# Convolution and retention mixer layer followed by top-4 mixture-of-experts feed-forward

A Trainium2 kernel in raw Bass, and a series of changes to it. Each change is traced through the code, then its result is given.

SP streams weight chunks into a 12-slot `ring`, and TensorE multiplies them into eight PSUM banks whose turns outside the expert loop are counted by `filled` and `emptied`. After the mixer and the router, every engine runs a loop over rounds of 64 slots and, inside it, over 16 expert pairs; SP's round 0 is written out before its loop. In each pair Pool copies the pair's routing columns into `rgc`, VectorE builds the selection matrices `P` and `Pg`, and TensorE gathers tokens, applies the two expert layers and scatters the results back, while ScalarE and VectorE empty the banks. Most working buffers are views into one `arena`, so bytes are reused across phases. All order between engines, and most order between dependent instructions of one engine, comes from semaphore counts written out by hand.

## The inputs

The reference program's inputs, by name, type and shape:

~~~text
x_prompt: float32 [1, 256, 1024]
x_sample: float32 [8, 1, 1024]
state_conv: float32 [1, 8, 2, 1024]
state_ret: float32 [1, 8, 4, 256, 512]
norm1: float32 [1, 1024]
w_in: float32 [1, 1024, 11264]
conv_w: float32 [1, 3, 1024]
w_a: float32 [1, 1024, 1024]
w_b: float32 [1, 2048, 1024]
w_o: float32 [1, 1024, 1024]
norm2: float32 [1, 1024]
w_router: float32 [1, 1024, 32]
b_router: float32 [1, 32]
w_e1: float32 [1, 32, 1024, 2048]
b_e1: float32 [1, 32, 2048]
w_e2: float32 [1, 32, 1024, 1024]
b_e2: float32 [1, 32, 1024]
norm_f: float32 [1024]
~~~

## The kernel

This version passes the check below. Parts that the changes do not touch are left out, as marked.

~~~python
import concourse.bass as bass
from concourse import mybir
from contextlib import ExitStack
import numpy as np
F32 = mybir.dt.float32
I32 = mybir.dt.int32
ALU = mybir.AluOpType
ACT = mybir.ActivationFunctionType
AX = mybir.AxisListType
D = 1024
LP = 256
NS = 8
T = LP + NS
TT = 3
ROWS = (128, 128, NS)
KD = D // 128
H = 4
DK = D // H
DV = 2 * DK
NV = DV // 128
PAST = 2048
E = 32
TOP = 4
SLOTS = 64
PAIRS = E // 2
MAX_ROUNDS = -(-T // SLOTS)
ALPHA = 1.702
LIMIT = 7.0
EPS = 1e-5
NOT_ROUTED = 4096.0
RING = 12
CH = 2048
MIXER_CHUNKS = 5 * RING
PAIR_CHUNKS = 2 * RING
COUNTED = PAIR_CHUNKS - 4
C_COS, C_SIN, C_COSK, C_SINK = 0, T, 2 * T, 3 * T
C_MASK = 4 * T
C_ID = C_MASK + H * LP
C_TRI = C_ID + 128
C_KDEC = C_TRI + 128
C_SLOT = C_KDEC + 2 * H
C_THR = C_SLOT + SLOTS
N_CONST = C_THR + MAX_ROUNDS
W_CB, W_CC, W_CH, W_Q, W_K, W_V, W_G, W_GA, W_GB = (0, 1024, 2048, 3072, 4096, 5120, 7168, 9216, 10240)
R_STATE, R_CONV, R_NORM, N_PAR = 0, 2 * NS, 2 * NS + 3, 2 * NS + 4
def gamma(h):
    return 1.0 - 2.0 ** (-5 - h)
# ... lines 48 to 71 left out
    def use(name, bank):
        count[bank] += 1
        plan[name] = (bank, count[bank])
    def proj(name, n=4):
        for j in range(n):
            use((name, j), j)
# ... lines 78 to 123 left out
def build(nc, a, o):
    plan, uses = bank_plan()
    ctx = ExitStack()
    with ctx:
        def sb(name, shape, dt=F32):
            return ctx.enter_context(nc.sbuf_tensor(name, shape, dt))
        def sem(name):
            return ctx.enter_context(nc.semaphore(name))
        ring = sb("ring", [128, RING, CH])
        hx = sb("hx", [128, TT, D])
        cst = sb("cst", [128, N_CONST])
        par = sb("par", [128, KD, N_PAR])
        ones = sb("ones", [128, 128])
        stat = sb("stat", [128, 16])
        router = sb("router", [128, KD, E])
        router_b = sb("router_b", [128, E])
        rg = sb("rg", [128, 2, TT, E])
        rgc = sb("rgc", [128, 2, TT, 2])
        small = sb("small", [128, 12, E])
        rounds_i = sb("rounds_i", [128, 1], I32)
        arena = sb("arena", [128, 21700])
        def view(at, *dims):
            n = int(np.prod(dims))
            assert at + n <= 21700
            v = arena[:, at:at + n]
            if len(dims) == 2:
                v = v.rearrange("p (a b) -> p a b", a=dims[0])
            if len(dims) == 3:
                v = v.rearrange("p (a b c) -> p a b c", a=dims[0], b=dims[1])
            return v
        squares_out = view(8704, TT, D)
        xnT = view(0, KD, T)
        xsT = view(2112, KD, 32)
        rT = view(2368, H * NV, T)
        xn = view(2368, TT, D)
        prow = view(15100, 1024)
        sg = view(6592, 2, 4, T)
        qT = view(8704, 4, T)
        kT = view(9760, 4, T)
        rot = view(10816, 4, T)
        v_sb = view(11872, 2, DV)
        vs_sb = view(12896, 128)
# ... lines 166 to 172 left out
        S = [view(17480 + 1024 * n, 2, DV) for n in range(3)]
        vb = [view(20552 + 512 * n, DV) for n in range(2)]
        cc = view(8704, 4, T)
        U = view(9760, 4, T + 2)
# ... lines 177 to 184 left out
        P = view(6208, TT * 2, SLOTS)
# ... lines 186 to 200 left out
        psum = [ctx.enter_context(nc.psum_tensor(f"bank{n}", [128, 512], F32)) for n in range(8)]
        cos, sin = cst[:, C_COS:C_COS + T], cst[:, C_SIN:C_SIN + T]
        cosk, sink = cst[:, C_COSK:C_COSK + T], cst[:, C_SINK:C_SINK + T]
        ident = cst[:, C_ID:C_ID + 128]
        tri = cst[:, C_TRI:C_TRI + 128]
        slot_no = cst[:, C_SLOT:C_SLOT + SLOTS]
        def mask(h, n):
            return cst[:, C_MASK + h * LP:C_MASK + h * LP + n]
        v_dram = nc.dram_tensor("v_decode", (H, NS, DV), F32, kind="Internal").ap()
        chunk = [sem(f"chunk{n}") for n in range(RING)]
        chunk_used = sem("chunk_used")
        filled = [sem(f"filled{n}") for n in range(8)]
        emptied = [sem(f"emptied{n}") for n in range(8)]
        x_in, cst_in, prow_in, row0_out = sem("x_in"), sem("cst_in"), sem("prow_in"), sem("row0_out")
        const_set = sem("const_set")
        sumsq, mean1, root1, xn_ready = sem("sumsq"), sem("mean1"), sem("root1"), sem("xn_ready")
        xsT_ready = sem("xsT_ready")
        dve, act = sem("dve"), sem("act")
        qk_ready = sem("qk_ready")
        vs_out = [sem("vs_out0"), sem("vs_out1")]
        gate_sig, st_out = sem("gate_sig"), sem("st_out")
# ... lines 222 to 232 left out
        selected, routed, rounds_ready, gT_ready = sem("selected"), sem("routed"), sem("rounds_ready"), sem("gT_ready")
        cols_ready, pick_ready, P_ready = sem("cols_ready"), sem("pick_ready"), sem("P_ready")
        gathered, xg_lo, xg_hi = sem("gathered"), sem("xg_lo"), sem("xg_hi")
        pg_turned, pgT_ready = sem("pg_turned"), sem("pgT_ready")
        up_done, g_clip, u_clip, sig_ready, ug_ready, act_ready = (sem("up_done"), sem("g_clip"), sem("u_clip"),
                                                                   sem("sig_ready"), sem("ug_ready"), sem("act_ready"))
# ... lines 239 to 242 left out
        def fill(pe, name):
            bank, n = plan[name]
            if n > 1:
                pe.wait_ge(emptied[bank], n - 1)
            return psum[bank]
        def fills(ins, name):
            ins.then_inc(filled[plan[name][0]], 1)
        def read(eng, name):
            bank, n = plan[name]
            eng.wait_ge(filled[bank], n)
            return psum[bank]
        def empties(ins, name):
            ins.then_inc(emptied[plan[name][0]], 1)
        w_in = a["w_in"][0]
        def cols(w, c):
            return [w[512 * n:512 * (n + 1), c:c + 512].rearrange("(k p) n -> p k n", p=128) for n in range(2)]
        def mixer_chunks():
            def group(w, c, last):
                return [(x, last) for x in cols(w, c)]
# ... lines 262 to 281 left out
        def _(sp):
            sp.dma_start(hx[:, 0:2, :], a["x_prompt"][0].rearrange("(t p) d -> p t d", p=128)).then_inc(x_in, 16)
            sp.dma_start(hx[0:NS, 2, :], a["x_sample"][:, 0, :]).then_inc(x_in, 16)
            sp.dma_start(cst[:, :], a["tables"]).then_inc(cst_in, 16)
            mixer = list(mixer_chunks())
            assert len(mixer) == MIXER_CHUNKS
            def slot_free(n):
                bank, use = plan[mixer[n][1]]
                sp.wait_ge(filled[bank], use)
            for n, (src, _) in enumerate(mixer):
                if n >= RING:
                    slot_free(n - RING)
                sp.dma_start(ring[:, n % RING, :].rearrange("p (k n) -> p k n", k=4), src).then_inc(chunk[n % RING], 16)
            def pair_order():
                return [(True, e, k) for e in range(2) for k in range(8)] + [(False, e, k) for e in range(2) for k in range(4)]
            def used(it, n):
                w1, e, k = pair_order()[n]
                if k == (7 if w1 else 3):
                    sp.wait_ge(up_done if w1 else down_done, 2 * it + (e + 1))
                else:
                    before = 7 * e + k if w1 else 14 + 3 * e + k
                    sp.wait_ge(chunk_used, COUNTED * it + (before + 1))
            def load_pair(it, pair, first=False):
                for n, (w1, e, k) in enumerate(pair_order()):
                    dst = ring[:, n % RING, :]
                    if w1:
                        src = w1_rows[bass.ds(2 * pair + e, 1), k].rearrange("e p n -> p (e n)")
                    else:
                        src = w2_rows[bass.ds(2 * pair + e, 1), k].rearrange("e p two n -> p (e two) n")
                        dst = dst.rearrange("p (two n) -> p two n", two=2)
                    if n >= RING:
                        used(it, n - RING)
                    elif first:
                        slot_free(MIXER_CHUNKS - RING + n)
                    else:
                        used(it - 1, n + RING)
                    sp.dma_start(dst, src).then_inc(chunk[n % RING], 16)
            load_pair(0, 0, first=True)
            with sp.Fori(1, PAIRS) as pair:
                load_pair(pair, pair)
            sp.wait_ge(rounds_ready, 1)
            rounds = sp.value_load(rounds_i[0:1, 0:1], min_val=1, max_val=MAX_ROUNDS)
            with sp.If(rounds > 1):
                with sp.Fori(1, rounds) as r:
                    with sp.Fori(0, PAIRS) as pair:
                        load_pair(r * PAIRS + pair, pair)
            for t in range(TT):
                sp.wait_ge(y_scaled, t + 1)
                dst = o["y_prompt"][0, 128 * t:128 * (t + 1), :] if t < 2 else o["y_sample"][:, 0, :]
                sp.dma_start(dst, hx[0:ROWS[t], t, :]).then_inc(y_out, 16)
            sp.wait_ge(y_out, 16 * TT)
        @block.gpsimd
        def _(pool):
            pool.memset(ones[:, :], 1.0).then_inc(const_set, 1)
            pool.memset(rg[:, 0, :, :], -NOT_ROUTED).then_inc(const_set, 1)
            pool.memset(rg[:, 1, :, :], 0.0).then_inc(const_set, 1)
            pool.memset(qsm[:, :, :, :], 0.0).then_inc(const_set, 1)
            pool.memset(xsT[:, :, :], 0.0).then_inc(const_set, 1)
            pool.memset(stat[:, :], 1.0).then_inc(const_set, 1)
            src = a["state_ret"][0]
            total = H * NS
            def load(n):
                h, b = divmod(n, NS)
                if n >= 3:
                    pool.wait_ge(S_out[n % 3], 16 * (n // 3))
                    was_h, was_b = divmod(n - 3, NS)
                    if was_b == NS - 1:
                        pool.wait_ge(filled[5], plan[("rs", was_h)][1])
                    else:
                        pool.wait_ge(S_read, (NS - 1) * was_h + was_b + 1)
                pool.dma_start(S[n % 3], src[b, h].rearrange("(k p) v -> p k v", p=128)).then_inc(S_in[n % 3], 16)
            def load_v(n):
                h, b = divmod(n, NS)
                if b == 0:
                    pool.wait_ge(vs_out[h % 2], 64 * (h // 2 + 1))
                if n >= 2:
                    pool.wait_ge(S_new, n - 1)
                pool.dma_start(vb[n % 2], v_dram[h, b:b + 1, :].to_broadcast([128, DV])).then_inc(vb_in[n % 2], 16)
            for n in range(3):
                load(n)
# ... lines 362 to 380 left out
            pool.dma_start(b2[0:E, :], a["b_e2"][0]).then_inc(late_in, 16)
            pool.dma_start(n2b[:, :], a["norm2"][0:1, :].to_broadcast([128, D])).then_inc(late_in, 16)
            pool.dma_start(nfb[:, :], a["norm_f"].rearrange("(o n) -> o n", o=1).to_broadcast([128, D])).then_inc(late_in, 16)
            pool.wait_ge(routed, 1)
            pool.wait_ge(rounds_ready, 1)
            rounds = pool.value_load(rounds_i[0:1, 0:1], min_val=1, max_val=MAX_ROUNDS)
            with pool.Fori(0, rounds) as r:
                with pool.Fori(0, PAIRS) as pair:
                    it = r * PAIRS + pair
                    e = 2 * pair
                    pool.wait_ge(P_ready, 2 * it)
                    pool.tensor_copy(rgc[:, :, :, :], rg[:, :, :, bass.ds(e, 2)]).then_inc(cols_ready, 1)
                    pool.wait_ge(up_done, 2 * it)
                    pool.tensor_copy(pick[:, :, :],
                                     cst[:, bass.ds(e + C_ID, 2)].rearrange("p (e o) -> p e o", o=1)
                                     .to_broadcast([128, 2, SLOTS])).then_inc(pick_ready, 1)
                pool.wait_ge(cols_ready, PAIRS * (r + 1))
                pool.tensor_tensor(rg[:, 0, :, :], rg[:, 0, :, :],
                                   cst[:, C_THR + 1:C_THR + 2].rearrange("p (a o) -> p a o", a=1).to_broadcast([128, TT, E]),
                                   ALU.subtract).then_inc(round_done, 1)
                pool.wait_ge(round_done, r + 1)
        @block.scalar
        def _(ac):
            ac.dma_start(prow[R_STATE:R_STATE + 2 * NS, :], a["state_conv"][0].rearrange("b w d -> (b w) d")).then_inc(prow_in, 16)
            ac.dma_start(prow[R_CONV:R_CONV + 3, :], a["conv_w"][0]).then_inc(prow_in, 16)
            ac.dma_start(prow[R_NORM:R_NORM + 1, :], a["norm1"]).then_inc(prow_in, 16)
            ac.dma_start(router[:, :, :], a["w_router"][0].rearrange("(k p) e -> p k e", p=128)).then_inc(prow_in, 16)
            ac.dma_start(router_b[:, :], a["b_router"].to_broadcast([128, E])).then_inc(prow_in, 16)
            ac.dma_start(o["conv_sample"][0, :, 0, :], a["state_conv"][0, :, 1, :]).then_inc(row0_out, 16)
            ac.wait_ge(x_in, 32)
            ac.wait_ge(const_set, 6)
            for t, n in enumerate(ROWS):
                ac.activation(squares_out[0:n, t, :], hx[0:n, t, :], ACT.Square, accum_out=stat[0:n, t:t + 1]).then_inc(sumsq, 1)
            ac.wait_ge(mean1, 1)
            ac.activation(stat[:, 6:9], stat[:, 3:6], ACT.Sqrt).then_inc(root1, 1)
            ac.wait_ge(emptied[4], plan["par"][1])
            for k in range(1, KD, 2):
                name = (f"xT{k // 4}", k % 4)
                ins = ac.activation(xnT[:, k, :], read(ac, name)[:, 0:T], ACT.Copy, scale=par[:, k, R_NORM:R_NORM + 1])
                empties(ins, name)
            def norm_head(h):
                ac.wait_ge(emptied[4], plan[("rsT", h)][1])
                for g in range(2):
                    ac.wait_ge(emptied[6 + g], plan[("out", h, g)][1])
                if h >= 1:
                    ac.wait_ge(filled[5], plan[("ss", h - 1)][1])
                ac.activation(sq[:, :, :], rT[:, NV * h:NV * (h + 1), :], ACT.Square).then_inc(sq_ready, 1)
                bank = read(ac, ("ss", h))
                if h >= 1:
                    ac.wait_ge(rT_ready, h)
                ins = ac.activation(rinv[:, :], bank[:, 0:T], ACT.Sqrt, scale=1.0 / DV, bias=stat[:, 15:16])
                empties(ins, ("ss", h))
            def decode_scale(h):
                for b in range(NS):
                    n = NS * h + b
                    ac.wait_ge(S_in[n % 3], 16 * (n // 3 + 1))
                    ac.activation(S[n % 3], S[n % 3], ACT.Copy, scale=gamma(h)).then_inc(S_scaled, 1)
# ... lines 438 to 494 left out
            for g in range(2):
# ... lines 496 to 499 left out
                ins = ac.activation(ctok[0:NS + 2, 512 * g:512 * (g + 1)], bank[0:NS + 2, :], ACT.Copy)
                empties(ins, f"ct{g}")
            ac.wait_ge(emptied[4], plan["ct0"][1])
            ac.wait_ge(emptied[5], plan["ct1"][1])
            ac.dma_start(o["conv_prompt"][0, 0], ctok[0:2, :]).then_inc(ctok_out, 16)
            ac.dma_start(o["conv_sample"][0, :, 1, :], ctok[2:2 + NS, :]).then_inc(ctok_out, 16)
            for name, dst in (("ga", merged), ("gb", gbs)):
                for g in range(2):
                    for j in range(4):
                        use = ((name, g), j)
                        bank = read(ac, use)
                        if name == "ga" and g == 0 and j == 0:
                            ac.wait_ge(rT_ready, H)
                        if name == "gb" and g == 0 and j == 0:
                            ac.wait_ge(filled[3], plan[(("wa", 1), 3)][1])
                        ins = ac.activation(dst[:, 4 * g + j, :], bank[:, 0:T], ACT.Sigmoid)
                        empties(ins, use)
            for t, n in enumerate(ROWS):
                for c in range(2):
                    ac.wait_ge(emptied[2 * t + c], plan[("wo", t, c)][1])
                ac.activation(squares_out[0:n, t, :], hx[0:n, t, :], ACT.Square,
                              accum_out=stat[0:n, t:t + 1]).then_inc(sumsq2, 1)
            ac.wait_ge(mean2, 1)
            ac.activation(stat[:, 6:9], stat[:, 3:6], ACT.Sqrt).then_inc(root2, 1)
            for t, n in enumerate(ROWS):
                ac.wait_ge(neg_max, t + 1)
                ac.activation(small[0:n, 8 + t, :], small[0:n, t, :], ACT.Exp, bias=stat[0:n, 9 + t:10 + t]).then_inc(gate_exp, 1)
            ac.wait_ge(rounds_ready, 1)
            rounds = ac.value_load(rounds_i[0:1, 0:1], min_val=1, max_val=MAX_ROUNDS)
            with ac.Fori(0, rounds) as r:
                with ac.Fori(0, PAIRS) as pair:
                    it = r * PAIRS + pair
                    ac.wait_ge(gathered, 2 * it + 1)
                    ac.activation(xgT[:, 0:4, :], psum[6][:, :].rearrange("p (k s) -> p k s", k=4), ACT.Copy).then_inc(xg_lo, 1)
                    ac.wait_ge(pg_turned, it + 1)
                    ac.activation(pgT[:, :], psum[5][:, 0:T], ACT.Copy).then_inc(pgT_ready, 1)
                    for e in range(2):
                        ac.wait_ge(g_clip, 2 * it + e + 1)
                        ac.activation(sig[:, e, :], gcl[:, e, :], ACT.Sigmoid, scale=ALPHA).then_inc(sig_ready, 1)
                    for e in range(2):
                        ac.wait_ge(act_turned, 2 * it + e + 1)
                        ac.activation(actT[:, e, :], psum[5][:, :], ACT.Copy).then_inc(actT_ready, 1)
            for t, n in enumerate(ROWS):
                if t == 0:
                    ac.wait_ge(added, 6 * PAIRS * rounds)
                ac.activation(squares_out[0:n, t, :], hx[0:n, t, :], ACT.Square,
                              accum_out=stat[0:n, t:t + 1]).then_inc(sumsq3, 1)
            ac.wait_ge(mean3, 1)
            ac.activation(stat[:, 6:9], stat[:, 3:6], ACT.Sqrt).then_inc(root3, 1)
            ac.wait_ge(row0_out, 16)
            ac.wait_ge(st_out, 16 * H)
        @block.vector
        def _(v):
            steps = [0]
            def own(ins):
                steps[0] += 1
                ins.then_inc(dve, 1)
            def settle():
                v.wait_ge(dve, steps[0])
            def mean_to(src, dst, out_sem):
                v.tensor_scalar(dst, src, 1.0 / D, EPS, ALU.mult, ALU.add).then_inc(out_sem, 1)
            empties(v.tensor_copy(par[:, :, :], read(v, "par")[:, 0:KD * N_PAR].rearrange("p (k n) -> p k n", k=KD)), "par")
            v.wait_ge(const_set, 6)
            own(v.memset(stat[:, 15:16], EPS))
            v.wait_ge(sumsq, 3)
            mean_to(stat[:, 0:3], stat[:, 3:6], mean1)
            v.wait_ge(root1, 1)
            own(v.reciprocal(stat[:, 9:12], stat[:, 6:9]))
            settle()
            for t, n in enumerate(ROWS):
                v.tensor_scalar(xn[0:n, t, :], hx[0:n, t, :], stat[0:n, 9 + t:10 + t], None, ALU.mult).then_inc(xn_ready, 1)
            v.wait_ge(emptied[4], plan["par"][1])
            for k in range(0, KD, 2):
                name = (f"xT{k // 4}", k % 4)
                ins = v.tensor_scalar(xnT[:, k, :], read(v, name)[:, 0:T], par[:, k, R_NORM:R_NORM + 1], None, ALU.mult)
                empties(ins, name)
            for j in range(4):
                v.wait_ge(emptied[j], plan[("xT1", j)][1])
            v.tensor_copy(xsT[:, :, 0:NS], xnT[:, :, LP:T]).then_inc(xsT_ready, 1)
            def rotate(name, dst, cs, sn):
                for n in range(2):
                    a0, a1 = ((name, 2 * n), (name, 2 * n + 1))
                    x1, x2 = read(v, a0)[:, 0:T], read(v, a1)[:, 0:T]
                    own(v.tensor_tensor(rot[:, 0, :], x1, cs, ALU.mult))
                    own(v.tensor_tensor(rot[:, 1, :], x2, sn, ALU.mult))
                    ins = v.tensor_tensor(rot[:, 2, :], x1, sn, ALU.mult)
                    empties(ins, a0)
                    ins = v.tensor_tensor(rot[:, 3, :], x2, cs, ALU.mult)
                    empties(ins, a1)
                    settle()
                    v.wait_ge(emptied[2 * n], plan[a0][1])
                    v.wait_ge(emptied[2 * n + 1], plan[a1][1])
                    v.tensor_tensor(dst[:, 2 * n, :], rot[:, 0, :], rot[:, 1, :], ALU.subtract).then_inc(qk_ready, 1)
                    v.tensor_tensor(dst[:, 2 * n + 1, :], rot[:, 2, :], rot[:, 3, :], ALU.add).then_inc(qk_ready, 1)
                    v.wait_ge(qk_ready, qk[0] + 2)
                    qk[0] += 2
            qk = [0]
            def decode(h):
                for b in range(NS):
# ... lines 599 to 603 left out
                    v.scalar_tensor_tensor(S[n % 3][:, 1, :], vb[n % 2], ks[:, h % 2, NS + b:NS + b + 1],
                                           S[n % 3][:, 1, :], ALU.mult, ALU.add).then_inc(S_new, 1)
                ins = v.tensor_copy(rs_t[:, :], read(v, ("rs", h))[:, 0:128])
                empties(ins, ("rs", h))
# ... lines 608 to 611 left out
            def finish_head(h):
                v.wait_ge(emptied[5], plan[("ss", h)][1])
                own(v.reciprocal(rinv[:, :], rinv[:, :]))
                settle()
                for j in range(NV):
                    own(v.tensor_tensor(sg[:, h % 2, j, :], sg[:, h % 2, j, :], rinv[:, :], ALU.mult))
                settle()
                for j in range(NV):
                    ins = v.tensor_tensor(rT[:, NV * h + j, :], rT[:, NV * h + j, :], sg[:, h % 2, j, :], ALU.mult)
                ins.then_inc(rT_ready, 1)
# ... lines 622 to 667 left out
                def tap(j, i):
                    return par[:, 4 * g + j, R_CONV + i:R_CONV + i + 1]
# ... lines 670 to 740 left out
            def top(t, i):
                return small[0:ROWS[t], 3, 8 * t + i:8 * t + i + 1]
            for t, n in enumerate(ROWS):
                v.tensor_scalar(stat[0:n, 9 + t:10 + t], top(t, 0), -1.0, None, ALU.mult).then_inc(neg_max, 1)
            for t, n in enumerate(ROWS):
                gt, eq, ceq = small[0:n, 4, :], small[0:n, 5, :], small[0:n, 6, :]
# ... lines 747 to 757 left out
                settle()
                v.tensor_tensor(rg[0:n, 1, t, :], gt, ceq, ALU.add).then_inc(selected, 1)
                v.wait_ge(selected, t + 1)
            bank = read(v, "rank")
# ... lines 762 to 789 left out
            v.wait_ge(routed, 1)
            ins = v.tensor_copy(gT[0:E, :], read(v, "gT")[0:E, 0:T])
            ins.then_inc(gT_ready, 1)
            for t, n in enumerate(ROWS):
                for c in range(2):
                    name = ("b2", t, c)
                    bank = read(v, name)
                    ins = v.tensor_tensor(hx[0:n, t, 512 * c:512 * (c + 1)], hx[0:n, t, 512 * c:512 * (c + 1)],
                                          bank[0:n, :], ALU.add)
                    empties(ins, name)
            for b in range(4):
                v.wait_ge(emptied[b], uses[b])
            v.wait_ge(rounds_ready, 1)
            rounds = v.value_load(rounds_i[0:1, 0:1], min_val=1, max_val=MAX_ROUNDS)
            slots = slot_no.rearrange("p (o s) -> p o s", o=1).to_broadcast([128, 2 * TT, SLOTS])
            def per_slot(n):
                return rgc[:, n, :, :].rearrange("p t (e o) -> p (t e) o", o=1).to_broadcast([128, 2 * TT, SLOTS])
            with v.Fori(0, rounds) as r:
                with v.Fori(0, PAIRS) as pair:
                    it = r * PAIRS + pair
                    v.wait_ge(cols_ready, it + 1)
                    v.wait_ge(pg_turned, it)
                    v.tensor_tensor(P, slots, per_slot(0), ALU.is_equal).then_inc(P_ready, 1)
                    v.wait_ge(P_ready, 2 * it + 1)
                    v.tensor_tensor(Pg, P, per_slot(1), ALU.mult).then_inc(P_ready, 1)
                    v.wait_ge(gathered, 2 * it + 2)
                    v.tensor_copy(xgT[:, 4:8, :], psum[7][:, :].rearrange("p (k s) -> p k s", k=4)).then_inc(xg_hi, 1)
                    for e in range(2):
                        v.wait_ge(up_done, 2 * it + e + 1)
                        v.tensor_scalar(gcl[:, e, :], psum[2 * e][:, :], LIMIT, None, ALU.min).then_inc(g_clip, 1)
                        v.tensor_scalar(ucl[:, e, :], psum[2 * e + 1][:, :], LIMIT, -LIMIT, ALU.min, ALU.max).then_inc(u_clip, 1)
                        v.wait_ge(g_clip, 2 * it + e + 1)
                        v.wait_ge(u_clip, 2 * it + e + 1)
                        v.scalar_tensor_tensor(ucl[:, e, :], ucl[:, e, :], 1.0, gcl[:, e, :], ALU.add, ALU.mult)\
                            .then_inc(ug_ready, 1)
                        v.wait_ge(ug_ready, 2 * it + e + 1)
                        v.wait_ge(sig_ready, 2 * it + e + 1)
                        v.tensor_tensor(acts[:, e, :], ucl[:, e, :], sig[:, e, :], ALU.mult).then_inc(act_ready, 1)
                    for e in range(2):
                        v.wait_ge(down_done, 2 * it + e + 1)
                        v.tensor_copy(ysb[SLOTS * e:SLOTS * (e + 1), 0:512], psum[4][0:64, :]).then_inc(y_ready, 1)
                        v.tensor_copy(ysb[SLOTS * e:SLOTS * (e + 1), 512:1024], psum[4][64:128, :]).then_inc(y_ready, 1)
                    for t, n in enumerate(ROWS):
                        for c in range(2):
                            v.wait_ge(combined, 6 * it + 2 * t + c + 1)
                            v.tensor_tensor(hx[0:n, t, 512 * c:512 * (c + 1)], hx[0:n, t, 512 * c:512 * (c + 1)],
                                            psum[6 + c][0:n, :], ALU.add).then_inc(added, 1)
                    v.wait_ge(added, 6 * (it + 1))
            v.wait_ge(sumsq3, 3)
            mean_to(stat[:, 0:3], stat[:, 3:6], mean3)
            v.wait_ge(root3, 1)
            own(v.reciprocal(stat[:, 9:12], stat[:, 6:9]))
            settle()
            for t, n in enumerate(ROWS):
                v.scalar_tensor_tensor(hx[0:n, t, :], hx[0:n, t, :], stat[0:n, 9 + t:10 + t], nfb[0:n, :],
                                       ALU.mult, ALU.mult).then_inc(y_scaled, 1)
        @block.tensor
        def _(pe):
            at = [0]
            def chunk_ready(n):
                pe.wait_ge(chunk[n % RING], 16 * (n // RING + 1))
            def weight(n, k):
                return ring[:, n % RING, 512 * k:512 * (k + 1)]
            def project(name, rhs, groups=1):
                first = at[0]
                at[0] += 2 * groups
                for j in range(4):
                    bank = fill(pe, (name, j))
                    for k in range(KD * groups):
                        n = first + k // 4
                        if j == 0 and k % 4 == 0:
                            chunk_ready(n)
                        ins = pe.matmul(bank[:, 0:T], weight(n, k % 4)[:, 128 * j:128 * (j + 1)], rhs[:, k, :],
                                        start=k == 0, stop=k == KD * groups - 1)
                    fills(ins, (name, j))
            pe.wait_ge(cst_in, 16)
            pe.wait_ge(prow_in, 80)
            bank = fill(pe, "par")
            for k in range(KD):
                ins = pe.transpose(bank[:, N_PAR * k:N_PAR * (k + 1)], prow[0:N_PAR, 128 * k:128 * (k + 1)],
                                   ident[0:N_PAR, 0:N_PAR])
            fills(ins, "par")
# ... lines 872 to 896 left out
            def squares(h):
                bank = fill(pe, ("ss", h))
                pe.wait_ge(sq_ready, h + 1)
                for j in range(NV):
                    ins = pe.matmul(bank[:, 0:T], ones[:, :], sq[:, j, :], start=j == 0, stop=j == NV - 1)
                fills(ins, ("ss", h))
# ... lines 903 to 1031 left out
            for t, n in enumerate(ROWS):
                ins = pe.transpose(bank[0:E, 128 * t:128 * t + n], rg[0:n, 1, t, :], ident[0:n, 0:n])
            fills(ins, "gT")
            pe.wait_ge(gT_ready, 1)
# ... lines 1036 to 1044 left out
            pe.wait_ge(rounds_ready, 1)
            rounds = pe.value_load(rounds_at, min_val=1, max_val=MAX_ROUNDS)
            uses_before = MIXER_CHUNKS // RING
            with pe.Fori(0, rounds) as r:
                with pe.Fori(0, PAIRS) as pair:
                    it = r * PAIRS + pair
                    def slot_ready(n):
                        pe.wait_ge(chunk[n % RING], 32 * it + 16 * (uses_before + n // RING + 1))
                    pe.wait_ge(P_ready, 2 * it + 2)
                    pe.wait_ge(added, 6 * it)
                    for half in range(2):
                        for k in range(4 * half, 4 * half + 4):
                            for t, n in enumerate(ROWS):
                                ins = pe.matmul(psum[6 + half][:, 128 * (k % 4):128 * (k % 4 + 1)],
                                                xn2[0:n, t, 128 * k:128 * (k + 1)],
                                                P[0:n, 2 * t:2 * t + 2, :],
                                                start=t == 0, stop=t == TT - 1)
                        ins.then_inc(gathered, 1)
                    pe.wait_ge(actT_ready, 2 * it)
                    for t, n in enumerate(ROWS):
                        ins = pe.transpose(psum[5][:, 128 * t:128 * t + n],
                                           Pg[0:n, 2 * t:2 * t + 2, :].rearrange("p e s -> p (e s)"), ident[0:n, 0:n])
                    ins.then_inc(pg_turned, 1)
                    pe.wait_ge(pick_ready, it + 1)
                    for e in range(2):
# ... lines 1070 to 1072 left out
                        for k in range(-1, KD):
                            if k >= 0:
                                slot_ready(KD * e + k)
                            for q in range(2):
                                for half in range(2):
                                    out = psum[2 * e + q][64 * half:64 * (half + 1), :]
                                    c = D * q + 512 * half
                                    if k < 0:
                                        pe.matmul(out, pick[:, e, :], b1[:, c:c + 512], start=True, stop=False)
                                    else:
                                        ins = pe.matmul(out, xgT[:, k, 64 * e:64 * (e + 1)],
                                                        ring[:, (KD * e + k) % RING, c:c + 512], start=False, stop=k == KD - 1)
                            if k >= 0:
                                ins.then_inc(up_done if k == KD - 1 else chunk_used, 1)
                    for e in range(2):
                        pe.wait_ge(act_ready, 2 * it + e + 1)
                        if e == 0:
                            pe.wait_ge(pgT_ready, it + 1)
                        else:
                            pe.wait_ge(actT_ready, 2 * it + e)
                        for k in range(4):
                            ins = pe.transpose(psum[5][:, 128 * k:128 * (k + 1)], acts[:, e, 128 * k:128 * (k + 1)], ident)
                        ins.then_inc(act_turned, 1)
                        pe.wait_ge(actT_ready, 2 * it + e + 1)
                        pe.wait_ge(y_ready, 4 * it + 2 * e)
                        for f in range(KD):
                            n = 2 * KD + 4 * e + f // 2
                            if f % 2 == 0:
                                slot_ready(n)
                            lhs = actT[:, e, 128 * (f % 4) + 64 * (f // 4):128 * (f % 4) + 64 * (f // 4) + 64]
                            for half in range(2):
                                c = D * (f % 2) + 512 * half
                                ins = pe.matmul(psum[4][64 * half:64 * (half + 1), :], lhs, ring[:, n % RING, c:c + 512],
                                                start=f == 0, stop=f == KD - 1)
                            if f % 2 == 1:
                                ins.then_inc(down_done if f == KD - 1 else chunk_used, 1)
                    pe.wait_ge(y_ready, 4 * it + 4)
                    for t, n in enumerate(ROWS):
                        for c in range(2):
                            if t:
                                pe.wait_ge(added, 6 * it + 2 * t + c - 1)
                            pe.matmul(psum[6 + c][0:n, :], pgT[:, 128 * t:128 * t + n], ysb[:, 512 * c:512 * (c + 1)],
                                      start=True, stop=True).then_inc(combined, 1)
INPUTS = ["x_prompt", "x_sample", "state_conv", "state_ret", "norm1", "w_in", "conv_w", "w_a", "w_b", "w_o", "norm2",
          "w_router", "b_router", "w_e1", "b_e1", "w_e2", "b_e2", "norm_f"]
OUTPUTS = [("y_prompt", (1, LP, D)), ("y_sample", (NS, 1, D)), ("conv_prompt", (1, 1, 2, D)),
           ("ret_prompt", (1, 1, H, DK, DV)), ("conv_sample", (1, NS, 2, D)), ("ret_sample", (1, NS, H, DK, DV))]
def kernel(**inputs):
    import concourse.bacc as bacc
    from concourse.bass_utils import run_bass_kernel_spmd
    nc = bacc.Bacc("TRN2", target_bir_lowering=False, num_devices=1)
    arrays = {name: np.ascontiguousarray(inputs[name]) for name in INPUTS}
    arrays["tables"] = shape_constants()
    a = {n: nc.dram_tensor(f"in_{n}", x.shape, F32, kind="ExternalInput").ap() for n, x in arrays.items()}
    o = {n: nc.dram_tensor(f"out_{n}", s, F32, kind="ExternalOutput").ap() for n, s in OUTPUTS}
    build(nc, a, o)
    r = run_bass_kernel_spmd(nc, [{f"in_{n}": x for n, x in arrays.items()}], core_ids=[0])
    return tuple(r.results[0][f"out_{n}"] for n, _ in OUTPUTS)
~~~

## The check

Each version is built for the chip and then run in the instruction-level simulator with its race detector on. The run must end, and the outputs must be finite and agree with the reference within bounds. A version can fail by a data race (a PSUM bank conflict among them), a semaphore race, a deadlock, NaN or inf, wrong values, a read of memory that it has not written, or a refusal by the build. The simulator fills memory that was never written with NaN and refuses most reads of bytes that still belong to an earlier tile.

## Change 1, to the kernel above

~~~diff
--- before.py
+++ after.py
@@ -395,9 +395,7 @@
                                      cst[:, bass.ds(e + C_ID, 2)].rearrange("p (e o) -> p e o", o=1)
                                      .to_broadcast([128, 2, SLOTS])).then_inc(pick_ready, 1)
                 pool.wait_ge(cols_ready, PAIRS * (r + 1))
-                pool.tensor_tensor(rg[:, 0, :, :], rg[:, 0, :, :],
-                                   cst[:, C_THR + 1:C_THR + 2].rearrange("p (a o) -> p a o", a=1).to_broadcast([128, TT, E]),
-                                   ALU.subtract).then_inc(round_done, 1)
+                pool.tensor_scalar(rg[:, 0, :, :], rg[:, 0, :, :], -float(SLOTS), None, ALU.add).then_inc(round_done, 1)
                 pool.wait_ge(round_done, r + 1)
         @block.scalar
         def _(ac):
~~~

At the end of each round, Pool now lowers `rg[:, 0, :, :]` by adding the immediate `-float(SLOTS)` with `tensor_scalar`, where it subtracted a broadcast column of `cst` with `tensor_tensor`. Two things are to be checked: whether the column at `C_THR + 1` holds `SLOTS` in every partition, and whether the in-place update stays ordered by `cols_ready` and `round_done` against the copies into `rgc`.

`MAX_ROUNDS = -(-T // SLOTS)` is 5 for 264 tokens and 64 slots. VectorE builds `P` by comparing `per_slot(0)`, the copy of plane `rg[:, 0]`, with the 64 columns of `slot_no`. Each round serves one window of 64, so the plane has to drop by 64 between rounds. `-float(SLOTS)` is -64.0 in every partition, whatever the table column holds. Adding -64.0 to small whole numbers is exact in fp32, and entries left at `-NOT_ROUTED` move from -4096 to no lower than -4416, further from any slot.

Each of the 16 copies in a round increments `cols_ready` once, so `pool.wait_ge(cols_ready, PAIRS * (r + 1))` passes only when every read of `rg` in rounds 0 to r is done. The update uses one access pattern for input and output, increments `round_done` once, and Pool waits for `r + 1` before the next round's first copy. That wait is the one that the Trainium skill's GPSIMD Engine Reference asks for when a Pool instruction reads partitions that a different core wrote in the preceding one, so it is enough here, where each core reads back its own partitions. VectorE's loop reads `rgc`, not `rg`. Both orders are kept.

Verdict: it passes the check.

Result: the version passed the check.

## Change 2, to the kernel above

~~~diff
--- before.py
+++ after.py
@@ -542,7 +542,7 @@
             for t, n in enumerate(ROWS):
                 if t == 0:
                     ac.wait_ge(added, 6 * PAIRS * rounds)
-                ac.activation(squares_out[0:n, t, :], hx[0:n, t, :], ACT.Square,
+                ac.activation(acts[0:n, :, :].rearrange("p a b -> p (a b)"), hx[0:n, t, :], ACT.Square,
                               accum_out=stat[0:n, t:t + 1]).then_inc(sumsq3, 1)
             ac.wait_ge(mean3, 1)
             ac.activation(stat[:, 6:9], stat[:, 3:6], ACT.Sqrt).then_inc(root3, 1)
~~~

The final `ACT.Square` pass writes its elementwise output, for each of the three row groups, into `acts` in place of `squares_out`. Two things are to be checked: whether every transpose that reads `acts` has finished once `added` reaches `6 * PAIRS * rounds`, and whether three successive writes to the same bytes of `acts` are ordered as the race detector requires.

TensorE issues the transposes of `acts[:, e, 128 * k:128 * (k + 1)]` ahead of the pair's six combine matmuls, each of which carries `.then_inc(combined, 1)`. The Trainium skill (TensorE: Matmul & The Clock Gate) states that matmuls start and complete in program order, and a transpose is a matmul. VectorE adds once per step of `combined`, so `added` gains 6 per pair and reaches `6 * PAIRS * rounds` only after the last transpose. The first place holds.

`squares_out[0:n, t, :]` gave each row group its own 1024 columns. `acts[0:n, :, :].rearrange("p a b -> p (a b)")` does not contain `t`: groups 0 and 1 write the same 1024 columns on 128 partitions, and group 2 writes them on 8. The loop's only wait stands under `if t == 0`. Each pass increments `sumsq3`, but ScalarE does not wait for it between passes.

The write for `t` = 1 therefore starts with no proof that the write for `t` = 0 has ended, which is a data race. A chip would lose nothing: VectorE goes on to read the sums in `stat`, one column per group, and not these squares.

Verdict: it fails with a data race.

Result: the version failed with a data race.

~~~text
RaceCondition: Single-core race (core 0)
WRITE(arena) without proper synchronization with prior op WRITE(arena) which is Activation instruction #258, but this WRITE is only synchronized with Activation instructions through #257.
Prior Instruction I-1349 : ACT Activation wait:S[added]>=R[Activation_tmp_1346] out=[dt.float32@arena_set+10440:[[21700, 128], [1, 1024]], dt.float32@stat_set:[[16, 128], [1, 1]]] in=[dt.float32@hx_set:[[3072, 128], [1, 1024]], 0, 1, 0] func=ActivationFunctionType.Square  update:S[sumsq3]++1
Current Instruction I-1350 : ACT Activation out=[dt.float32@arena_set+10440:[[21700, 128], [1, 1024]], dt.float32@stat_set+1:[[16, 128], [1, 1]]] in=[dt.float32@hx_set+1024:[[3072, 128], [1, 1024]], 0, 1, 0] func=ActivationFunctionType.Square  update:S[sumsq3]++1
~~~

## Change 3, on top of change 1

~~~diff
--- before.py
+++ after.py
@@ -151,11 +151,11 @@
             if len(dims) == 3:
                 v = v.rearrange("p (a b c) -> p a b c", a=dims[0], b=dims[1])
             return v
-        squares_out = view(8704, TT, D)
         xnT = view(0, KD, T)
         xsT = view(2112, KD, 32)
         rT = view(2368, H * NV, T)
         xn = view(2368, TT, D)
+        junk = view(2368 + 3072, 1024)
         prow = view(15100, 1024)
         sg = view(6592, 2, 4, T)
         qT = view(8704, 4, T)
@@ -212,7 +212,7 @@
         filled = [sem(f"filled{n}") for n in range(8)]
         emptied = [sem(f"emptied{n}") for n in range(8)]
         x_in, cst_in, prow_in, row0_out = sem("x_in"), sem("cst_in"), sem("prow_in"), sem("row0_out")
-        const_set = sem("const_set")
+        const_set, par_T = sem("const_set"), sem("par_T")
         sumsq, mean1, root1, xn_ready = sem("sumsq"), sem("mean1"), sem("root1"), sem("xn_ready")
         xsT_ready = sem("xsT_ready")
         dve, act = sem("dve"), sem("act")
@@ -408,10 +408,10 @@
             ac.wait_ge(x_in, 32)
             ac.wait_ge(const_set, 6)
             for t, n in enumerate(ROWS):
-                ac.activation(squares_out[0:n, t, :], hx[0:n, t, :], ACT.Square, accum_out=stat[0:n, t:t + 1]).then_inc(sumsq, 1)
+                ac.activation(junk[0:n, :], hx[0:n, t, :], ACT.Square, accum_out=stat[0:n, t:t + 1]).then_inc(sumsq, 1)
             ac.wait_ge(mean1, 1)
             ac.activation(stat[:, 6:9], stat[:, 3:6], ACT.Sqrt).then_inc(root1, 1)
-            ac.wait_ge(emptied[4], plan["par"][1])
+            ac.wait_ge(par_T, 1)
             for k in range(1, KD, 2):
                 name = (f"xT{k // 4}", k % 4)
                 ins = ac.activation(xnT[:, k, :], read(ac, name)[:, 0:T], ACT.Copy, scale=par[:, k, R_NORM:R_NORM + 1])
@@ -515,7 +515,7 @@
             for t, n in enumerate(ROWS):
                 for c in range(2):
                     ac.wait_ge(emptied[2 * t + c], plan[("wo", t, c)][1])
-                ac.activation(squares_out[0:n, t, :], hx[0:n, t, :], ACT.Square,
+                ac.activation(acts[0:n, :, :].rearrange("p a b -> p (a b)"), hx[0:n, t, :], ACT.Square,
                               accum_out=stat[0:n, t:t + 1]).then_inc(sumsq2, 1)
             ac.wait_ge(mean2, 1)
             ac.activation(stat[:, 6:9], stat[:, 3:6], ACT.Sqrt).then_inc(root2, 1)
@@ -540,7 +540,7 @@
             for t, n in enumerate(ROWS):
                 if t == 0:
                     ac.wait_ge(added, 6 * PAIRS * rounds)
-                ac.activation(squares_out[0:n, t, :], hx[0:n, t, :], ACT.Square,
+                ac.activation(acts[0:n, :, :].rearrange("p a b -> p (a b)"), hx[0:n, t, :], ACT.Square,
                               accum_out=stat[0:n, t:t + 1]).then_inc(sumsq3, 1)
             ac.wait_ge(mean3, 1)
             ac.activation(stat[:, 6:9], stat[:, 3:6], ACT.Sqrt).then_inc(root3, 1)
@@ -556,7 +556,7 @@
                 v.wait_ge(dve, steps[0])
             def mean_to(src, dst, out_sem):
                 v.tensor_scalar(dst, src, 1.0 / D, EPS, ALU.mult, ALU.add).then_inc(out_sem, 1)
-            empties(v.tensor_copy(par[:, :, :], read(v, "par")[:, 0:KD * N_PAR].rearrange("p (k n) -> p k n", k=KD)), "par")
+            v.tensor_copy(par[:, :, :], read(v, "par")[:, 0:KD * N_PAR].rearrange("p (k n) -> p k n", k=KD)).then_inc(par_T, 1)
             v.wait_ge(const_set, 6)
             own(v.memset(stat[:, 15:16], EPS))
             v.wait_ge(sumsq, 3)
@@ -566,7 +566,7 @@
             settle()
             for t, n in enumerate(ROWS):
                 v.tensor_scalar(xn[0:n, t, :], hx[0:n, t, :], stat[0:n, 9 + t:10 + t], None, ALU.mult).then_inc(xn_ready, 1)
-            v.wait_ge(emptied[4], plan["par"][1])
+            v.wait_ge(par_T, 1)
             for k in range(0, KD, 2):
                 name = (f"xT{k // 4}", k % 4)
                 ins = v.tensor_scalar(xnT[:, k, :], read(v, name)[:, 0:T], par[:, k, R_NORM:R_NORM + 1], None, ALU.mult)
~~~

The change replaces `squares_out` by `junk` in the first `ACT.Square` pass and `acts` in the later two, and signals the copy into `par` through `par_T`. Two things are to be checked: whether the writes into `junk` and `acts` are ordered and touch no live arena data, and whether `emptied[4]` reaches every count that `fill` and the other waits take from `plan`.

`junk` covers arena columns 5440 to 6463, directly behind `xn` at 2368 to 5439, and `xn` is written only after `root1`. The first pass writes `junk[0:n, :]` for each `t`, so groups 0 and 1 both write those 1024 columns on all 128 partitions. The waits on `x_in` and `const_set` stand before the loop, and none stands inside it. Each pass increments `sumsq`, for which VectorE waits but ScalarE does not. The second Square starts with nothing showing that the first has ended: a data race on the arena. Nobody needs these squares, so this overlap alone would not harm a chip. The `acts` passes repeat the pattern.

There is a second fault. The copy into `par` now increments `par_T`, yet `plan` still counts `par` as a use of bank 4. The next `fill` of that bank waits for `emptied[4]` to reach `n - 1`, one more than it can get, and TensorE stops. The Squares need only SP's two `x_in` loads and Pool's six memsets, so the race is met before that stop can end the run.

Verdict: it fails with a data race.

Result: the version failed with a data race.

~~~text
RaceCondition: Single-core race (core 0)
WRITE(arena) without proper synchronization with prior op WRITE(arena) which is Activation instruction #7, but this WRITE is only synchronized with Activation instructions through #0.
Prior Instruction I-965 : ACT Activation wait:S[const_set]>=6 out=[dt.float32@arena_set+5440:[[21700, 128], [1, 1024]], dt.float32@stat_set:[[16, 128], [1, 1]]] in=[dt.float32@hx_set:[[3072, 128], [1, 1024]], 0, 1, 0] func=ActivationFunctionType.Square  update:S[sumsq]++1
Current Instruction I-966 : ACT Activation out=[dt.float32@arena_set+5440:[[21700, 128], [1, 1024]], dt.float32@stat_set+1:[[16, 128], [1, 1]]] in=[dt.float32@hx_set+1024:[[3072, 128], [1, 1024]], 0, 1, 0] func=ActivationFunctionType.Square  update:S[sumsq]++1
~~~

## Change 4, to the kernel above

~~~diff
--- before.py
+++ after.py
@@ -27,6 +27,7 @@
 ALPHA = 1.702
 LIMIT = 7.0
 EPS = 1e-5
+PRIMED = 1
 NOT_ROUTED = 4096.0
 RING = 12
 CH = 2048
@@ -297,7 +298,7 @@
             def used(it, n):
                 w1, e, k = pair_order()[n]
                 if k == (7 if w1 else 3):
-                    sp.wait_ge(up_done if w1 else down_done, 2 * it + (e + 1))
+                    sp.wait_ge(up_done if w1 else down_done, 2 * it + (e + 1 + (PRIMED if w1 else 0)))
                 else:
                     before = 7 * e + k if w1 else 14 + 3 * e + k
                     sp.wait_ge(chunk_used, COUNTED * it + (before + 1))
@@ -388,9 +389,9 @@
                 with pool.Fori(0, PAIRS) as pair:
                     it = r * PAIRS + pair
                     e = 2 * pair
-                    pool.wait_ge(P_ready, 2 * it)
+                    pool.wait_ge(P_ready, 2 * it + PRIMED)
                     pool.tensor_copy(rgc[:, :, :, :], rg[:, :, :, bass.ds(e, 2)]).then_inc(cols_ready, 1)
-                    pool.wait_ge(up_done, 2 * it)
+                    pool.wait_ge(up_done, 2 * it + PRIMED)
                     pool.tensor_copy(pick[:, :, :],
                                      cst[:, bass.ds(e + C_ID, 2)].rearrange("p (e o) -> p e o", o=1)
                                      .to_broadcast([128, 2, SLOTS])).then_inc(pick_ready, 1)
@@ -401,6 +402,7 @@
                 pool.wait_ge(round_done, r + 1)
         @block.scalar
         def _(ac):
+            ac.sem_inc(actT_ready, PRIMED)
             ac.dma_start(prow[R_STATE:R_STATE + 2 * NS, :], a["state_conv"][0].rearrange("b w d -> (b w) d")).then_inc(prow_in, 16)
             ac.dma_start(prow[R_CONV:R_CONV + 3, :], a["conv_w"][0]).then_inc(prow_in, 16)
             ac.dma_start(prow[R_NORM:R_NORM + 1, :], a["norm1"]).then_inc(prow_in, 16)
@@ -531,7 +533,7 @@
                     it = r * PAIRS + pair
                     ac.wait_ge(gathered, 2 * it + 1)
                     ac.activation(xgT[:, 0:4, :], psum[6][:, :].rearrange("p (k s) -> p k s", k=4), ACT.Copy).then_inc(xg_lo, 1)
-                    ac.wait_ge(pg_turned, it + 1)
+                    ac.wait_ge(pg_turned, it + (1 + PRIMED))
                     ac.activation(pgT[:, :], psum[5][:, 0:T], ACT.Copy).then_inc(pgT_ready, 1)
                     for e in range(2):
                         ac.wait_ge(g_clip, 2 * it + e + 1)
@@ -541,7 +543,7 @@
                         ac.activation(actT[:, e, :], psum[5][:, :], ACT.Copy).then_inc(actT_ready, 1)
             for t, n in enumerate(ROWS):
                 if t == 0:
-                    ac.wait_ge(added, 6 * PAIRS * rounds)
+                    ac.wait_ge(added, 6 * PAIRS * rounds + PRIMED)
                 ac.activation(squares_out[0:n, t, :], hx[0:n, t, :], ACT.Square,
                               accum_out=stat[0:n, t:t + 1]).then_inc(sumsq3, 1)
             ac.wait_ge(mean3, 1)
@@ -551,6 +553,8 @@
         @block.vector
         def _(v):
             steps = [0]
+            for primed in (P_ready, added, y_ready):
+                v.sem_inc(primed, PRIMED)
             def own(ins):
                 steps[0] += 1
                 ins.then_inc(dve, 1)
@@ -808,14 +812,14 @@
                 with v.Fori(0, PAIRS) as pair:
                     it = r * PAIRS + pair
                     v.wait_ge(cols_ready, it + 1)
-                    v.wait_ge(pg_turned, it)
+                    v.wait_ge(pg_turned, it + PRIMED)
                     v.tensor_tensor(P, slots, per_slot(0), ALU.is_equal).then_inc(P_ready, 1)
-                    v.wait_ge(P_ready, 2 * it + 1)
+                    v.wait_ge(P_ready, 2 * it + (1 + PRIMED))
                     v.tensor_tensor(Pg, P, per_slot(1), ALU.mult).then_inc(P_ready, 1)
                     v.wait_ge(gathered, 2 * it + 2)
                     v.tensor_copy(xgT[:, 4:8, :], psum[7][:, :].rearrange("p (k s) -> p k s", k=4)).then_inc(xg_hi, 1)
                     for e in range(2):
-                        v.wait_ge(up_done, 2 * it + e + 1)
+                        v.wait_ge(up_done, 2 * it + (e + 1 + PRIMED))
                         v.tensor_scalar(gcl[:, e, :], psum[2 * e][:, :], LIMIT, None, ALU.min).then_inc(g_clip, 1)
                         v.tensor_scalar(ucl[:, e, :], psum[2 * e + 1][:, :], LIMIT, -LIMIT, ALU.min, ALU.max).then_inc(u_clip, 1)
                         v.wait_ge(g_clip, 2 * it + e + 1)
@@ -834,7 +838,7 @@
                             v.wait_ge(combined, 6 * it + 2 * t + c + 1)
                             v.tensor_tensor(hx[0:n, t, 512 * c:512 * (c + 1)], hx[0:n, t, 512 * c:512 * (c + 1)],
                                             psum[6 + c][0:n, :], ALU.add).then_inc(added, 1)
-                    v.wait_ge(added, 6 * (it + 1))
+                    v.wait_ge(added, 6 * it + (6 + PRIMED))
             v.wait_ge(sumsq3, 3)
             mean_to(stat[:, 0:3], stat[:, 3:6], mean3)
             v.wait_ge(root3, 1)
@@ -846,6 +850,8 @@
         @block.tensor
         def _(pe):
             at = [0]
+            for primed in (pg_turned, up_done):
+                pe.sem_inc(primed, PRIMED)
             def chunk_ready(n):
                 pe.wait_ge(chunk[n % RING], 16 * (n // RING + 1))
             def weight(n, k):
@@ -1093,8 +1099,8 @@
                         for k in range(4):
                             ins = pe.transpose(psum[5][:, 128 * k:128 * (k + 1)], acts[:, e, 128 * k:128 * (k + 1)], ident)
                         ins.then_inc(act_turned, 1)
-                        pe.wait_ge(actT_ready, 2 * it + e + 1)
-                        pe.wait_ge(y_ready, 4 * it + 2 * e)
+                        pe.wait_ge(actT_ready, 2 * it + (e + 1 + PRIMED))
+                        pe.wait_ge(y_ready, 4 * it + (2 * e + PRIMED))
                         for f in range(KD):
                             n = 2 * KD + 4 * e + f // 2
                             if f % 2 == 0:
@@ -1106,11 +1112,11 @@
                                                 start=f == 0, stop=f == KD - 1)
                             if f % 2 == 1:
                                 ins.then_inc(down_done if f == KD - 1 else chunk_used, 1)
-                    pe.wait_ge(y_ready, 4 * it + 4)
+                    pe.wait_ge(y_ready, 4 * it + (4 + PRIMED))
                     for t, n in enumerate(ROWS):
                         for c in range(2):
                             if t:
-                                pe.wait_ge(added, 6 * it + 2 * t + c - 1)
+                                pe.wait_ge(added, 6 * it + (2 * t + c - 1 + PRIMED))
                             pe.matmul(psum[6 + c][0:n, :], pgT[:, 128 * t:128 * t + n], ysb[:, 512 * c:512 * (c + 1)],
                                       start=True, stop=True).then_inc(combined, 1)
 INPUTS = ["x_prompt", "x_sample", "state_conv", "state_ret", "norm1", "w_in", "conv_w", "w_a", "w_b", "w_o", "norm2",
~~~

The change starts `actT_ready`, `P_ready`, `added`, `y_ready`, `pg_turned` and `up_done` at `PRIMED` and raises the thresholds of a number of their waits. Two things are to be checked: whether every wait of Pool, ScalarE, VectorE and SP on these semaphores counts the same completed work as before, and whether TensorE's waits on `P_ready`, `added` and `actT_ready` do so before it touches `Pg` and `psum[5]` to `psum[7]`.

Each of the six semaphores gets one extra count at the start, so a wait keeps its meaning if its threshold rises by 1. Pool's `2 * it + PRIMED`, ScalarE's `it + (1 + PRIMED)` and `6 * PAIRS * rounds + PRIMED`, VectorE's waits and SP's `(e + 1 + (PRIMED if w1 else 0))` all rise by 1. `down_done` is not primed and keeps its threshold. The first place holds.

TensorE keeps `pe.wait_ge(P_ready, 2 * it + 2)`. In pair 0 the count starts at 1, the write of `P` makes it 2 and the write of `Pg` makes it 3. The wait for 2 passes with only `P` written. The gather matmuls read `P` and are safe. The unchanged waits on `added` and `actT_ready` then ask for 0, and the transposes into `psum[5]` read `Pg[0:n, 2 * t:2 * t + 2, :]`.

VectorE issues the multiply into `Pg` after its own wait for 2, so it runs beside the gathers. Nothing TensorE has waited for covers the end of that write, so its read of `Pg` is a data race.

Verdict: it fails with a data race.

Result: the version failed with a data race.

~~~text
RaceCondition: Single-core race (core 0)
READ(arena) without proper synchronization with prior op WRITE(arena) which is DVE instruction #369, but this READ is only synchronized with DVE instructions through #368.
Prior Instruction I-2125 : DVE TensorTensor wait:S[P_ready]>=R[DVE_tmp_2122] out=[dt.float32@arena_set+6592:[[21700, 128], [1, 384]]] in=[dt.float32@arena_set+6208:[[21700, 128], [1, 384]], dt.float32@rgc_set+6:[[12, 128], [1, 6], [0, 64]]] op=AluOpType.mult  update:S[P_ready]++1
Current Instruction I-4046 :  PE Matmult wait:S[actT_ready]>=R[PE_tmp_4013] out=[dt.float32@bank5_set:[[512, 128], [1, 128]]] in=[dt.float32@cst_set+2080:[[2413, 128], [1, 128]], dt.float32@arena_set+6592:[[21700, 128], [1, 128]]] start_tensor_calc=True stop_tensor_calc=True is_transpose=True tile_size=(128, 128) tile_position=(0, 0) 
~~~

## Change 5, to the kernel above

~~~diff
--- before.py
+++ after.py
@@ -27,6 +27,7 @@
 ALPHA = 1.702
 LIMIT = 7.0
 EPS = 1e-5
+PRIMED = 1
 NOT_ROUTED = 4096.0
 RING = 12
 CH = 2048
@@ -297,7 +298,7 @@
             def used(it, n):
                 w1, e, k = pair_order()[n]
                 if k == (7 if w1 else 3):
-                    sp.wait_ge(up_done if w1 else down_done, 2 * it + (e + 1))
+                    sp.wait_ge(up_done if w1 else down_done, 2 * it + (e + 1 + (PRIMED if w1 else 0)))
                 else:
                     before = 7 * e + k if w1 else 14 + 3 * e + k
                     sp.wait_ge(chunk_used, COUNTED * it + (before + 1))
@@ -541,7 +542,7 @@
                         ac.activation(actT[:, e, :], psum[5][:, :], ACT.Copy).then_inc(actT_ready, 1)
             for t, n in enumerate(ROWS):
                 if t == 0:
-                    ac.wait_ge(added, 6 * PAIRS * rounds)
+                    ac.wait_ge(added, 6 * PAIRS * rounds + PRIMED)
                 ac.activation(squares_out[0:n, t, :], hx[0:n, t, :], ACT.Square,
                               accum_out=stat[0:n, t:t + 1]).then_inc(sumsq3, 1)
             ac.wait_ge(mean3, 1)
@@ -551,6 +552,8 @@
         @block.vector
         def _(v):
             steps = [0]
+            for primed in (P_ready, added, y_ready):
+                v.sem_inc(primed, PRIMED)
             def own(ins):
                 steps[0] += 1
                 ins.then_inc(dve, 1)
@@ -808,14 +811,14 @@
                 with v.Fori(0, PAIRS) as pair:
                     it = r * PAIRS + pair
                     v.wait_ge(cols_ready, it + 1)
-                    v.wait_ge(pg_turned, it)
+                    v.wait_ge(pg_turned, it + PRIMED)
                     v.tensor_tensor(P, slots, per_slot(0), ALU.is_equal).then_inc(P_ready, 1)
-                    v.wait_ge(P_ready, 2 * it + 1)
+                    v.wait_ge(P_ready, 2 * it + (1 + PRIMED))
                     v.tensor_tensor(Pg, P, per_slot(1), ALU.mult).then_inc(P_ready, 1)
                     v.wait_ge(gathered, 2 * it + 2)
                     v.tensor_copy(xgT[:, 4:8, :], psum[7][:, :].rearrange("p (k s) -> p k s", k=4)).then_inc(xg_hi, 1)
                     for e in range(2):
-                        v.wait_ge(up_done, 2 * it + e + 1)
+                        v.wait_ge(up_done, 2 * it + (e + 1 + PRIMED))
                         v.tensor_scalar(gcl[:, e, :], psum[2 * e][:, :], LIMIT, None, ALU.min).then_inc(g_clip, 1)
                         v.tensor_scalar(ucl[:, e, :], psum[2 * e + 1][:, :], LIMIT, -LIMIT, ALU.min, ALU.max).then_inc(u_clip, 1)
                         v.wait_ge(g_clip, 2 * it + e + 1)
@@ -834,7 +837,7 @@
                             v.wait_ge(combined, 6 * it + 2 * t + c + 1)
                             v.tensor_tensor(hx[0:n, t, 512 * c:512 * (c + 1)], hx[0:n, t, 512 * c:512 * (c + 1)],
                                             psum[6 + c][0:n, :], ALU.add).then_inc(added, 1)
-                    v.wait_ge(added, 6 * (it + 1))
+                    v.wait_ge(added, 6 * it + (6 + PRIMED))
             v.wait_ge(sumsq3, 3)
             mean_to(stat[:, 0:3], stat[:, 3:6], mean3)
             v.wait_ge(root3, 1)
@@ -846,6 +849,8 @@
         @block.tensor
         def _(pe):
             at = [0]
+            for primed in (pg_turned, up_done):
+                pe.sem_inc(primed, PRIMED)
             def chunk_ready(n):
                 pe.wait_ge(chunk[n % RING], 16 * (n // RING + 1))
             def weight(n, k):
@@ -1050,8 +1055,8 @@
                     it = r * PAIRS + pair
                     def slot_ready(n):
                         pe.wait_ge(chunk[n % RING], 32 * it + 16 * (uses_before + n // RING + 1))
-                    pe.wait_ge(P_ready, 2 * it + 2)
-                    pe.wait_ge(added, 6 * it)
+                    pe.wait_ge(P_ready, 2 * it + (2 + PRIMED))
+                    pe.wait_ge(added, 6 * it + PRIMED)
                     for half in range(2):
                         for k in range(4 * half, 4 * half + 4):
                             for t, n in enumerate(ROWS):
@@ -1060,7 +1065,7 @@
                                                 P[0:n, 2 * t:2 * t + 2, :],
                                                 start=t == 0, stop=t == TT - 1)
                         ins.then_inc(gathered, 1)
-                    pe.wait_ge(actT_ready, 2 * it)
+                    pe.wait_ge(actT_ready, 2 * it + PRIMED)
                     for t, n in enumerate(ROWS):
                         ins = pe.transpose(psum[5][:, 128 * t:128 * t + n],
                                            Pg[0:n, 2 * t:2 * t + 2, :].rearrange("p e s -> p (e s)"), ident[0:n, 0:n])
@@ -1089,12 +1094,12 @@
                         if e == 0:
                             pe.wait_ge(pgT_ready, it + 1)
                         else:
-                            pe.wait_ge(actT_ready, 2 * it + e)
+                            pe.wait_ge(actT_ready, 2 * it + (e + PRIMED))
                         for k in range(4):
                             ins = pe.transpose(psum[5][:, 128 * k:128 * (k + 1)], acts[:, e, 128 * k:128 * (k + 1)], ident)
                         ins.then_inc(act_turned, 1)
-                        pe.wait_ge(actT_ready, 2 * it + e + 1)
-                        pe.wait_ge(y_ready, 4 * it + 2 * e)
+                        pe.wait_ge(actT_ready, 2 * it + (e + 1 + PRIMED))
+                        pe.wait_ge(y_ready, 4 * it + (2 * e + PRIMED))
                         for f in range(KD):
                             n = 2 * KD + 4 * e + f // 2
                             if f % 2 == 0:
@@ -1106,11 +1111,11 @@
                                                 start=f == 0, stop=f == KD - 1)
                             if f % 2 == 1:
                                 ins.then_inc(down_done if f == KD - 1 else chunk_used, 1)
-                    pe.wait_ge(y_ready, 4 * it + 4)
+                    pe.wait_ge(y_ready, 4 * it + (4 + PRIMED))
                     for t, n in enumerate(ROWS):
                         for c in range(2):
                             if t:
-                                pe.wait_ge(added, 6 * it + 2 * t + c - 1)
+                                pe.wait_ge(added, 6 * it + (2 * t + c - 1 + PRIMED))
                             pe.matmul(psum[6 + c][0:n, :], pgT[:, 128 * t:128 * t + n], ysb[:, 512 * c:512 * (c + 1)],
                                       start=True, stop=True).then_inc(combined, 1)
 INPUTS = ["x_prompt", "x_sample", "state_conv", "state_ret", "norm1", "w_in", "conv_w", "w_a", "w_b", "w_o", "norm2",
~~~

The change starts `P_ready`, `added`, `y_ready`, `pg_turned` and `up_done` at `PRIMED` and raises thresholds of waits on these and on `actT_ready`. Two things are to be checked: whether `actT_ready` can reach `2 * it + PRIMED` when TensorE waits for it in the first pair, and whether Pool's waits on `P_ready` and `up_done` and ScalarE's on `pg_turned` admit only finished work.

`actT_ready` is not primed, and its increments come from ScalarE's copies into `actT`, which wait for `act_turned`. In pair 0 TensorE waits for `2 * it + PRIMED`, which is 1, before the `Pg` transposes. Its own transposes of `acts`, which raise `act_turned`, come later in its stream. ScalarE waits for TensorE and TensorE for ScalarE: a deadlock, once all other work has run out.

A race is met before that. Pool keeps `pool.wait_ge(P_ready, 2 * it)`, while `P_ready` starts at 1. The write of `P` in pair 0 makes it 2, so Pool's wait for pair 1 passes before the multiply into `Pg` is done. That multiply reads `per_slot(1)`, the second half of `rgc`, and Pool's copy overwrites all of `rgc`. VectorE and Pool run independently, so this is a data race on `rgc`.

Pool's earlier `up_done` wait asks for 0, so TensorE's stall cannot hold it. ScalarE's unraised `pg_turned` wait also passes early, but behind `gathered`, which needs `Pg` finished and 12 matmuls.

Verdict: it fails with a data race.

Result: the version failed with a data race.

~~~text
RaceCondition: Single-core race (core 0)
WRITE(rgc) without proper synchronization with prior op READ(rgc) which is DVE instruction #369, but this WRITE is only synchronized with DVE instructions through #368.
Prior Instruction I-2122 : DVE TensorTensor wait:S[P_ready]>=R[DVE_tmp_2119] out=[dt.float32@arena_set+6592:[[21700, 128], [1, 384]]] in=[dt.float32@arena_set+6208:[[21700, 128], [1, 384]], dt.float32@rgc_set+6:[[12, 128], [1, 6], [0, 64]]] op=AluOpType.mult  update:S[P_ready]++1
Current Instruction I-935 :  PL TensorCopy out=[dt.float32@rgc_set:[[12, 128], [1, 12]]] in=[dt.float32@rg_set:R[Pool_tmp_940][[192, 128], [32, 6], [1, 2]]]  update:S[cols_ready]++1
~~~
